# A change to a kernel

A Trainium2 kernel in raw Bass. Each change is traced through the code before it is run; then its result is given, and at the end why.

## The inputs

From the reference program:

~~~python
D_MODEL = 1024
BATCH = 1
SEQ = 1024
DEPTH = 2
DEC_BATCH = 1
DEC_SEQ = 64
PAST_LEN = 1024
CHUNK = 64
D_MIX = D_MODEL
A_WIDTH = D_MIX // 2
A_BLOCKS = 8
A_BLOCK_W = A_WIDTH // A_BLOCKS
CONV_W = 4
LRU_C = 8.0
B_HEAD_DIM = 64
B_WIDTH = D_MIX // 4
B_HEADS = B_WIDTH // B_HEAD_DIM
IDX_HEADS = 8
IDX_DIM = 32
TOPK_MAX = 256
C_HALF = 32
C_HEAD_DIM = 2 * C_HALF
C_WIDTH = D_MIX // 4
C_HEADS = C_WIDTH // C_HEAD_DIM
Q_BLOCK = 128
EPS = 1e-6
IN_SIZES = (A_WIDTH, A_WIDTH, B_WIDTH, B_WIDTH, B_WIDTH, B_WIDTH, IDX_HEADS * IDX_DIM, IDX_DIM, IDX_HEADS,
            C_WIDTH, C_WIDTH, C_WIDTH, C_WIDTH)
D_IN = sum(IN_SIZES)
kernel_name = 'hybrid_rglru_dsa_diffattn_stream_step'
~~~

The reference program's inputs, by name, type and shape:

~~~text
x_prompt: float32 [1, 1024, 1024]
x_sample: float32 [1, 64, 1024]
cache_a_conv: float32 [2, 1, 3, 512]
state_a_h: float32 [2, 1, 512]
cache_b_k: float32 [2, 1, 1024, 4, 64]
cache_b_v: float32 [2, 1, 1024, 4, 64]
cache_b_kidx: float32 [2, 1, 1024, 32]
cache_c_k: float32 [2, 1, 1024, 4, 64]
cache_c_v: float32 [2, 1, 1024, 4, 64]
norm_pre: float32 [2, 1024]
norm_post: float32 [2, 1024]
w_in: float32 [2, 1024, 3368]
w_out: float32 [2, 1024, 1024]
a_conv_w: float32 [2, 4, 512]
a_conv_b: float32 [2, 512]
a_rg_w: float32 [2, 8, 64, 64]
a_rg_b: float32 [2, 512]
a_in_w: float32 [2, 8, 64, 64]
a_in_b: float32 [2, 512]
a_lambda: float32 [2, 512]
c_lam_q1: float32 [2, 32]
c_lam_k1: float32 [2, 32]
c_lam_q2: float32 [2, 32]
c_lam_k2: float32 [2, 32]
c_subln: float32 [2, 64]
~~~

## The kernel

This version passes the check below. Parts that the changes do not touch are left out, as marked.

~~~python
import concourse.bass as bass
from concourse import mybir
from contextlib import ExitStack
DEPTH = 2
P = 128
DM = 1024
KT = DM // P
NPR, NSA = 1024, 64
N = NPR + NSA
NT = 9
SAMPLE = NT - 1
PAST = 1024
AW = 512
AJ = AW // P
TAPS = 4
AXW = (TAPS - 1) + NPR + (TAPS - 1) + NSA
ACW = AXW - (TAPS - 1)
AS0 = NPR + TAPS - 1
HB, DB = 4, 64
HC, DC = 4, 64
CHALF = 32
HI, DI = 8, 32
TOPK = 256
EPS = 1e-6
LRU_C = 8.0
BW = 256
UW = 256
BANK = 512
LOWEST = -3.4028234663852886e38
MASKED = -1e30
UNITS = ["iq", "ik", "ax0", "ax1", "cq", "bq", "ag0", "ag1", "ck", "bk", "bv", "bg", "cv", "cg"]
RING = 2
C_CONVW, C_CONVB, C_RB, C_IB, C_LAM, C_BUF, C_H0 = 0, 16, 20, 24, 28, 32, 44
C_GPRE, C_INIT, C_LAMV, C_SUB = 48, 56, 58, 58 + 4 * CHALF
C_N = C_SUB + DC
def rows(t):
    return P if t < SAMPLE else NSA
def width(t):
    return P * (t + 1) if t < SAMPLE else PAST + NSA
def pieces(w):
    return [(c, min(BANK, w - c)) for c in range(0, w, BANK)]
def even_pieces(w):
    n = -(-w // BANK)
    return [(w // n * i, BANK * i, w // n) for i in range(n)]
TOKENS = [(0, 384), (384, 384), (768, 320)]
FBANKS = 4
GATE = [(0, 364), (364, 364), (728, 363)]
TMG = [(0, 2), (2, 4), (4, 6), (6, 8), (8, 9)]
GATES_AT = [3, 5, 7, 9]
ROOT_AT = 14
SCORED = [t for t in range(NT) if width(t) > TOPK]
# ... lines 52 to 55 left out
SCW = _at
IXW = SCW // 2 + N
ORDER = [2, SAMPLE, 3, 0, 1, 4, 5, 6, 7]
BITS = 31
SPLITS = [6, 2, BITS - 8]
FIRST_PROJ = 3
BACKLOG = 4
YTR = 2
def units_of(t, kind):
    return 2 if (t, kind) == (SAMPLE, "B") else 4
ATT = [(t, kind, h) for t in ORDER for kind in "CB" for h in range(units_of(t, kind))]
NTH = [ORDER.index(t) for t, _, _ in ATT]
FIRST = [NTH.index(n) for n in range(NT)] + [len(ATT)]
FIRST_B = [FIRST[n] + 4 for n in range(NT)]
def maps_of(i):
    t, kind, _ = ATT[i]
    return 2 if kind == "C" and t != SAMPLE else 1
def last_map(n, kind):
    i = (FIRST_B[n] if kind == "C" else FIRST[n + 1]) - 1
    return ("qk", i, maps_of(i) - 1)
def schedule():
    units = ATT
    steps = []
    waiting = []
    finish = []
    def qk(i):
        return [("qk", i, m) for m in range(maps_of(i))]
    def some_proj():
        if not waiting:
            return []
        n, q = waiting.pop(0)
        return [("proj", n, q)] + ([("square", n)] if q == 3 else [])
    steps += qk(0)
    for i, (t, kind, h) in enumerate(units):
        nk = -(-width(t) // P)
        groups = [("tr", i, g) for g in range(-(-nk // 4))]
        nxt = qk(i + 1) if i + 1 < len(units) else []
        fill = []
        if i >= FIRST[ORDER.index(SAMPLE) + 1] + FIRST_PROJ and (kind == "C" or len(waiting) > BACKLOG):
            fill = some_proj()
        steps += nxt[:1]
        pv = [("pv", i - 1)] if i else []
        if len(groups) == 1:
            steps += pv
        if finish:
            steps.append(("rows", finish.pop(0)))
# ... lines 102 to 104 left out
        if len(groups) > 1:
            steps += pv
        steps += groups[1:]
        n = NTH[i]
        if i - FIRST[n] == YTR and n:
            steps.append(("ytr", n - 1))
            waiting += [(n - 1, q) for q in range(4)]
    steps.append(("pv", len(units) - 1))
    steps += [("rows", n) for n in finish]
    while waiting:
# ... lines 115 to 123 left out
    def mm(u, s, p):
        return [("mm", u, s, p, k) for k in range(KT)]
# ... lines 126 to 130 left out
    def after_piece(done):
        new = []
        if done in GATES_AT:
            j = GATES_AT.index(done)
            new += [("ga", j, g, p) for g in range(2) for p in range(3)]
        if done == ROOT_AT:
            new.append(("root",))
        return new
# ... lines 139 to 166 left out
KPIECES = [(u, s, p) for u in ("ck", "bk") for s in range(2) for p in range(len(TOKENS))]
STAGE = 384
STEPS = schedule()
FRONT = front()
STACKED = [n for n in range(NT) if ORDER[n] != SAMPLE]
PAD_C_AT = [FIRST_B[n] if ORDER[n] != SAMPLE else FIRST[n] + 1 for n in range(NT - 1)] + [None]
MAPS = [s for s in STEPS if s[0] == "qk"]
SLOT = {k: n for n, k in enumerate(MAPS)}
RINGJOB = {k: n for n, k in enumerate([("fm",) + s[1:4] if s[0] == "mm" else s for s in FRONT
                                       if s[0] in ("ga", "tm") or (s[0] == "mm" and s[4] == 0)])}
XJOB = {k: n for n, k in enumerate([s for s in FRONT if s[0] in ("xt", "iw", "iqs", "ix", "ixr")])}
UNIT_END = {u: ("fm", u, 1, 2) for u in UNITS[:10]} | {u: ("tm", u, len(TMG) - 1) for u in UNITS[10:]}
UNIT_END["ik"] = ("fm", "ik", 0, 2)
TJOB = {k: n for n, k in enumerate([s for s in STEPS if s[0] in ("tr", "ytr")])}
def groups_of(i):
    return -(-(-(-width(ATT[i][0]) // P)) // 4)
def build(nc, x0, w_in, acst, gate_w, npost, w_out, ckT, kidxT, vcache,
          y, o_k, o_ik, o_v, o_conv, o_h):
    f32, bf16, i32, u16 = mybir.dt.float32, mybir.dt.bfloat16, mybir.dt.int32, mybir.dt.uint16
    ALU = mybir.AluOpType
    ACT = mybir.ActivationFunctionType
    X = mybir.AxisListType.X
    ctx = ExitStack()
    with ctx:
        f32r = mybir.dt.float32r
        room = [nc.sbuf_base]
        def region(name, cols):
            at = (room[0] + 31) // 32 * 32
            room[0] = at + 4 * cols
            return nc.alloc_sbuf_tensor_at(name, [P, cols], f32, offset=at), at
        def rounded(name, cols, at):
            return nc.alloc_sbuf_tensor_at(name, [P, cols], f32r, offset=at)
        def sb(name, cols, dt=f32):
            at = (room[0] + 31) // 32 * 32
            room[0] = at + cols * (2 if dt == bf16 else 4)
            return nc.alloc_sbuf_tensor_at(name, [P, cols], dt, offset=at)
        r_xn, at_xn = region("r_xn", KT * N)
        r_qk, at_qk = region("r_qk", 8 * N)
        r_vg, at_vg = region("r_vg", NT * DM)
        r_ax, at_ax = region("r_ax", AJ * AXW)
        r_ag, at_ag = region("r_ag", AJ * N)
        r_ix, at_ix = region("r_ix", IXW)
        r_sc, at_sc = region("r_sc", SCW + 64)
        r_w, at_w = region("r_w", RING * KT * UW + 320)
        r_res, at_res = region("r_res", DM)
        r_q0, at_q0 = region("r_q0", DM)
        r_q1, at_q1 = region("r_q1", DM)
        cst = sb("cst", C_N)
        ident = sb("ident", P)
        diagm = sb("diagm", P, bf16)
        diag2 = sb("diag2", P, bf16)
        chunk = sb("chunk", P, bf16)
        mhalf = sb("mhalf", HC)
        selh = rounded("selh", P, (room[0] + 31) // 32 * 32)
        sell = rounded("sell", P, (room[0] + 31) // 32 * 32 + 4 * P)
        room[0] = (room[0] + 31) // 32 * 32 + 8 * P
        sm = sb("sm", 256)
        smi = sb("smi", 32, i32)
        xnT = r_xn[:, :].rearrange("p (k n) -> p k n", k=KT)
        kTc = r_xn[:, 0:4 * PAST].rearrange("p (c n) -> p c n", c=4)
        vc = r_xn[:, 4 * PAST:8 * PAST].rearrange("p (k n) -> p k n", k=8)
        wo = r_xn[:, 0:KT * DM].rearrange("p (k n) -> p k n", k=KT)
        qk = r_qk[:, :].rearrange("p (c n) -> p c n", c=8)
        QK0 = {"cq": 4, "bq": 6}
        vg = r_vg[:, :].rearrange("p (t n) -> p t n", t=NT)
        VG0 = {"bv": 0, "bg": 1, "cv": 2, "cg": 3}
        xt = [r_vg[:, t * DM:(t + 1) * DM] for t in range(NT)]
        xsq = r_qk[:, 4 * N:4 * N + DM]
        rl = [r_vg[:, b * N:(b + 1) * N] for b in range(2)]
        ac = [r_vg[:, j * ACW:(j + 1) * ACW] for j in range(AJ)]
        tw = [r_vg[:, (AJ + j) * ACW:(AJ + j + 1) * ACW] for j in range(AJ)]
        tall = r_vg[:, AJ * ACW:2 * AJ * ACW]
        ax = [r_ax[:, j * AXW:(j + 1) * AXW] for j in range(AJ)]
        yTb = [[vg[:, t, 256 + 512 * (c // 2) + P * (c % 2):256 + 512 * (c // 2) + P * (c % 2) + P]
                for t in range(NT)] for c in range(4)]
        yT4 = r_vg[:, :].rearrange("p (t a b c n) -> p t a b c n", t=NT, a=2, b=2, c=2)
        ag = r_ag[:, :].rearrange("p (j n) -> p j n", j=AJ)
        iks = rounded("iks", N, at_ix)
        ikcs = rounded("ikcs", PAST, at_ix + 4 * N)
        ikf = r_ix[:, N + PAST:2 * N + PAST]
        ikc = r_sc[:, SCW - PAST:SCW]
        iwT = r_sc[0:HI, SCW - PAST - N:SCW - PAST]
        iqs = [rounded("iqs%d" % b, HI * P, at_vg + 4 * (2 * N + b * HI * P)) for b in range(2)]
        iqp = [rounded("iq_" + b, 2 * N, at_qk + 4 * n * 2 * N) for n, b in enumerate(("hi", "lo"))]
        iq3 = [a[:, :].rearrange("p (c n) -> p c n", c=2) for a in iqp]
        iqs4 = [a[:, :].rearrange("p (g c n) -> p g c n", g=4, c=2) for a in iqs]
        kst = {"C": rounded("kst_c", 4 * N, at_qk)[:, :].rearrange("p (h n) -> p h n", h=4),
               "B": rounded("kst_b", 4 * N, at_ax)[:, :].rearrange("p (h n) -> p h n", h=4)}
        qc = [rounded("qc_" + b, 8 * P, at)[:, :].rearrange("p (g m c n) -> p g m c n", g=2, m=2, c=2)
              for b, at in (("hi", at_q0), ("lo", at_q1))]
        qb = [rounded("qb_" + b, 4 * P, at)[:, :].rearrange("p (g c n) -> p g c n", g=2, c=2)
              for b, at in (("hi", at_xn + 4 * KT * DM), ("lo", at_w + 4 * 3904))]
        kraw_st = [r_q1[:, b * STAGE:(b + 1) * STAGE] for b in range(2)]
        klo_st = [rounded("klo%d" % b, STAGE, at_q0 + 4 * b * STAGE) for b in range(2)]
        gpost = r_ix[:, SCW // 2:SCW // 2 + DM]
        xres = r_sc[:, 4 * N:4 * N + DM]
        qsc = r_res[:, 0:8 * NSA].rearrange("p (h c m n) -> p h c m n", h=2, c=2, m=2)
        qsb = r_res[:, 8 * NSA:12 * NSA].rearrange("p (c h n) -> p c h n", c=2, h=2)
        ksn = r_res[:, 12 * NSA:16 * NSA].rearrange("p (c n) -> p c n", c=4)
        ixh = r_ix[:, :].bitcast(bf16)
        unsel = {t: ixh[:, SC0[t]:SC0[t] + width(t)] for t in SCORED}
        eqs = ixh[:, SCW:SCW + N]
        eqn = r_ix[:, :].bitcast(u16)[:, SCW + N:SCW + 2 * N]
        sc = {t: r_sc[:, SC0[t]:SC0[t] + width(t)] for t in SCORED}
        ex = [r_sc[:, b * N:(b + 1) * N] for b in range(4)]
        ring = [r_w[:, b * KT * UW:(b + 1) * KT * UW].rearrange("p (k n) -> p k n", k=KT) for b in range(RING)]
        pT = [r_w[:, b * NT * P:(b + 1) * NT * P].rearrange("p (k n) -> p k n", k=NT) for b in range(2)]
        yt = [r_w[:, 2 * NT * P + b * 512:2 * NT * P + (b + 1) * 512] for b in range(2)]
        ysq = r_w[:, 2 * NT * P + 1024:2 * NT * P + 1024 + DC]
        mixsq = r_w[:, :].bitcast(bf16)[:, 2 * (2 * NT * P + 1024 + DC):2 * (2 * NT * P + 1024 + DC) + DM]
        mixsq2 = mixsq.rearrange("p (s b) -> p s b", s=2)
        wg = r_res[:, :].rearrange("p (j g n) -> p j g n", j=AJ, g=2)
        res = r_res
        res2, gpost2 = (a[:, :].rearrange("p (s b) -> p s b", s=2) for a in (r_res, gpost))
        ssx, rsx = sm[:, 0:NT], sm[:, 16:16 + NT]
        iw = sm[:, 32:32 + NT * HI].rearrange("p (t h) -> p t h", t=NT)
        cnt, need = sm[:, 104:111], sm[:, 112:119]
        sp4, nsp8 = sm[:, 124:128], sm[:, 220:224]
        spt = sm[:, 128:144].rearrange("p (a j) -> p a j", a=4)
        lams = sm[:, 144:148]
        nlam = sm[:, 148:149]
        negm = sm[:, 152:156]
        den = sm[:, 156:160]
        rden = sm[:, 160:164]
        mixc = sm[:, 164:166]
        msc, rsc = sm[:, 168:172], sm[:, 172:176]
        sso, rso = sm[:, 176:178], sm[:, 178:180]
        hl = sm[:, 184:192].rearrange("p (j g) -> p j g", j=AJ)
        cvl = sm[:, 192:216].rearrange("p (j g c) -> p j g c", j=AJ, g=2)
        lamp = sm[:, 216:217]
        v, smask, cb, kb = smi[:, 0:7], smi[:, 7:14], smi[:, 14:21], smi[:, 21:28]
        bits = sb("bits", 32, i32)
        lamjunk = r_q1[:, 0:CHALF]
        sub2 = sb("sub2", DC)
        ps = ctx.enter_context(nc.psum_tensor("ps", [P, 8 * BANK], f32))
        slot_ap = [ps[:, 0:3 * BANK], ps[:, 3 * BANK:6 * BANK]]
        tbank = ps[:, 6 * BANK:7 * BANK]
        obank = ps[:, 7 * BANK:7 * BANK + 2 * DC]
        mixb = ps[:, 2 * BANK:4 * BANK].rearrange("p (s b) -> p s b", s=2)
        SEMS = []
        def sem(name):
            s = ctx.enter_context(nc.semaphore(name))
            SEMS.append(s)
            return s
        ring_filled = [sem("ring_filled%d" % b) for b in range(FBANKS)]
        ring_drained = [sem("ring_drained%d" % b) for b in range(FBANKS)]
        x_filled = [sem("x_filled0"), sem("x_filled1")]
        x_drained = [sem("x_drained0"), sem("x_drained1")]
        filled = [sem("filled_a"), sem("filled_b")]
        drained = [sem("drained_a"), sem("drained_b")]
        t_filled, t_drained = sem("t_filled"), sem("t_drained")
        o_filled, o_drained = sem("o_filled"), sem("o_drained")
        mix_filled, mix_drained = sem("mix_filled"), sem("mix_drained")
        x_in = [sem("x_in%d" % t) for t in range(NT)]
        cst_in, wg_zero, wg_in = sem("cst_in"), sem("wg_zero"), sem("wg_in")
        w_ready = [sem("w_ready0"), sem("w_ready1")]
        ikc_in = sem("ikc_in")
        ss_ready, rs_ready, xs_ready = sem("ss_ready"), sem("rs_ready"), sem("xs_ready")
        rl_used = sem("rl_used")
        pads = sem("pads")
        conv_done, cvl_done = sem("conv_done"), sem("cvl_done")
        sp_e, sp_ready = sem("sp_e"), sem("sp_ready")
        dve_step, pool_step = sem("dve_step"), sem("pool_step")
        tanh_ready, ez_ready, ez1_ready = sem("tanh_ready"), sem("ez_ready"), sem("ez1_ready")
        ikf_ready, high_ready, kc_high, kc_low = sem("ikf_ready"), sem("high_ready"), sem("kc_high"), sem("kc_low")
        kn_low = sem("kn_low")
        qc_hi, qc_lo, qb_hi, qb_lo = sem("qc_hi"), sem("qc_lo"), sem("qb_hi"), sem("qb_lo")
        qc_in, qb_in = sem("qc_in"), sem("qb_in")
        qs_ready, qp_zero = sem("qs_ready"), sem("qp_zero")
        kraw_ready, klo_ready, ksn_ready = sem("kraw_ready"), sem("klo_ready"), sem("ksn_ready")
        k_stored = [sem("k_stored0"), sem("k_stored1")]
        klo_in = [sem("klo_in0"), sem("klo_in1")]
        decay_done, gx_done = sem("decay_done"), sem("gx_done")
        m2_ready, root_ready = sem("m2_ready"), sem("root_ready")
        u_ready, h_ready, ya_ready = sem("u_ready"), sem("h_ready"), sem("ya_ready")
        hl_ready = sem("hl_ready")
        sel_ready = sem("sel_ready")
        lam_s, lam_e, lam_ready = sem("lam_s"), sem("lam_e"), sem("lam_ready")
        negm_ready, comb_ready = sem("negm_ready"), sem("comb_ready")
        yh_ready, y_ready = sem("yh_ready"), sem("y_ready")
        yT_ready = sem("yT_ready")
        sso_ready, rso_ready, res_ready = sem("sso_ready"), sem("rso_ready"), sem("res_ready")
        xres_in = sem("xres_in")
        kc_in, wo_in, gpost_in = sem("kc_in"), sem("wo_in"), sem("gpost_in")
        stored, y_stored, ik_stored = sem("stored"), sem("y_stored"), sem("ik_stored")
        setup = ctx.enter_context(nc.semaphore("setup"))
        bits_made = ctx.enter_context(nc.semaphore("bits_made"))
        diag_made = ctx.enter_context(nc.semaphore("diag_made"))
        with nc.Block() as block:
            @block.vector
            def _(dve):
                for b in range(BITS):
                    ins = nc.vector.memset(sm[:, 224 + b:225 + b], float(2 ** (BITS - 1 - b)))
                ins.then_inc(bits_made, 1)
                dve.wait_ge(bits_made, 1)
                nc.vector.tensor_copy(bits[:, 0:BITS], sm[:, 224:224 + BITS]).then_inc(bits_made, 1)
                dve.wait_ge(setup, 4)
                idr = r_xn[:, 0:P]
                nc.vector.tensor_copy(idr, ident[:, :]).then_inc(setup, 1)
                dve.wait_ge(setup, 5)
                fold = r_xn[:, P:P + DI]
                nc.vector.tensor_tensor(fold, idr[:, 0:DI], idr[:, DI:2 * DI], ALU.add).then_inc(setup, 1)
                dve.wait_ge(setup, 6)
                nc.vector.tensor_tensor(fold, fold, idr[:, 2 * DI:3 * DI], ALU.add).then_inc(setup, 1)
                dve.wait_ge(setup, 7)
                nc.vector.tensor_tensor(fold, fold, idr[:, 3 * DI:4 * DI], ALU.add).then_inc(setup, 1)
                dve.wait_ge(setup, 8)
                for n, m in enumerate((selh, sell)):
                    nc.vector.memset(m[:, :].bitcast(f32), 0.0).then_inc(setup, 1)
                    dve.wait_ge(setup, 9 + 3 * n)
                    for g in (n, n + 2):
                        nc.vector.tensor_copy(m[:, DI * g:DI * (g + 1)], fold).then_inc(setup, 1)
            @block.gpsimd
            def _(pool):
                nc.gpsimd.memset(ident[:, :], 0.0).then_inc(setup, 1)
                nc.gpsimd.memset(diagm[:, :], 0.0).then_inc(setup, 1)
                nc.gpsimd.memset(mhalf[:, :], -0.5)
                nc.gpsimd.memset(chunk[:, :], 0.0).then_inc(setup, 1)
                pool.wait_ge(setup, 3)
                nc.gpsimd.memset(chunk[0:64, 64:128], 1.0)
                nc.gpsimd.affine_select(out=ident[:, :], in_=ident[:, :], compare_op=ALU.not_equal, fill=1.0,
                                        base=0, pattern=[[-1, P]], channel_multiplier=1).then_inc(setup, 1)
                nc.gpsimd.affine_select(out=diagm[:, :], in_=diagm[:, :], compare_op=ALU.not_equal, fill=MASKED,
                                        base=0, pattern=[[-1, P]], channel_multiplier=1).then_inc(diag_made, 1)
                nc.gpsimd.memset(diag2[:, :], 0.0).then_inc(diag_made, 1)
                pool.wait_ge(diag_made, 2)
                for h in range(2):
                    nc.gpsimd.tensor_copy(diag2[0:NSA, NSA * h:NSA * (h + 1)], diagm[0:NSA, 0:NSA])
        def on_slot(key, w=3 * BANK, r=P):
            slot = slot_ap[SLOT[key] % 2][0:r, :]
            if ATT[key[1]][0] != SAMPLE and SLOT[key] % 2:
                slot = slot[:, BANK:]
            return slot[:, 0:min(w, slot.shape[1])]
        def wait_filled(eng, key):
            n = SLOT[key]
            eng.wait_ge(filled[n % 2], n // 2 + 1)
        def wait_drained(eng, key):
            n = SLOT[key]
            eng.wait_ge(drained[n % 2], n // 2 + 1)
        def drains(ins, key):
            return ins.then_inc(drained[SLOT[key] % 2], 1)
        def on_ring(key, w=BANK, r=P):
            b = RINGJOB[key] % FBANKS
            return ps[0:r, BANK * b:BANK * b + w]
        def wait_ring_filled(eng, key):
            n = RINGJOB[key]
            eng.wait_ge(ring_filled[n % FBANKS], n // FBANKS + 1)
        def wait_ring_drained(eng, key):
            n = RINGJOB[key]
            eng.wait_ge(ring_drained[n % FBANKS], n // FBANKS + 1)
        def drains_ring(ins, key):
            return ins.then_inc(ring_drained[RINGJOB[key] % FBANKS], 1)
        def wait_unit(eng, u, s):
            for p in range(len(TOKENS)):
                wait_ring_drained(eng, ("fm", u, s, p))
        def on_x(key, w=2 * BANK, r=P):
            b = FBANKS + 2 * (XJOB[key] % 2)
            return ps[0:r, BANK * b:BANK * b + w]
        def wait_x_filled(eng, key):
            n = XJOB[key]
            eng.wait_ge(x_filled[n % 2], n // 2 + 1)
        def wait_x_drained(eng, key):
            n = XJOB[key]
            eng.wait_ge(x_drained[n % 2], n // 2 + 1)
        def drains_x(ins, key):
            return ins.then_inc(x_drained[XJOB[key] % 2], 1)
        def tokens_ready(eng):
            for key in list(RINGJOB)[-FBANKS:]:
                wait_ring_drained(eng, key)
        def sample_v(kt, kind, h):
            n = 2 * DB if kind == "B" else DB
            col = (0 if kind == "B" else BW) + n * h
            if kt < PAST // P:
                return vc[:, kt, col:col + n], P
            col = {"B": 0, "C": 2}[kind] * BW + n * h
            return vg[0:NSA, SAMPLE, col:col + n], NSA
        def evac_pT(eng, copy, i, g):
            r, w = P, width(ATT[i][0])
            eng.wait_ge(t_filled, TJOB[("tr", i, g)] + 1)
            if i >= 2 and g == 0:
                eng.wait_ge(o_filled, i - 1)
# ... lines 448 to 455 left out
        def combine(dve, link, i, f):
            t, kind, h = ATT[i]
            r, w = P, width(t)
            vec = nc.vector
# ... lines 460 to 477 left out
        def divide(dve, i, link):
            t, kind, h = ATT[i]
            n, r = NTH[i], rows(t)
            vec = nc.vector
# ... lines 482 to 504 left out
        for layer in range(DEPTH):
            x_from = y if layer else x0
            with nc.Block() as block:
                @block.sync
                def _(sp):
                    def load_x(t):
                        r0 = P * t
                        sp.dma_start(xt[t][0:rows(t), :], x_from[r0:r0 + rows(t), :]).then_inc(x_in[t], 16)
                    def load_unit(u):
                        if u >= RING:
                            wait_ring_filled(sp, UNIT_END[UNITS[u - RING]])
                        sp.dma_start(ring[u % RING], w_in[layer, u]).then_inc(w_ready[u % RING], 16)
# ... lines 517 to 548 left out
                    def cross_c(n):
                        r = rows(ORDER[n])
                        for half, ready in zip(qc, (qc_hi, qc_lo)):
                            sp.wait_ge(ready, 4 * STACKED.index(n) + 4)
                            for g in range(2):
                                for m in range(2):
                                    p0, p1 = DB * g + CHALF * m, DB * (1 - g) + CHALF * m
                                    sp.dma_start(half[p1:p1 + CHALF, g, m, :, 0:r].bitcast(f32),
                                                 half[p0:p0 + CHALF, g, m, :, 0:r].bitcast(f32))\
                                      .then_inc(qc_in, 16)
                    def cross_b(n):
                        r = rows(ORDER[n])
                        for half, ready in zip(qb, (qb_hi, qb_lo)):
                            sp.wait_ge(ready, 2 * STACKED.index(n) + 2)
                            for g in range(2):
                                sp.dma_start(half[DB * (1 - g):DB * (2 - g), g, :, 0:r].bitcast(f32),
                                             half[DB * g:DB * (g + 1), g, :, 0:r].bitcast(f32)).then_inc(qb_in, 16)
# ... lines 566 to 581 left out
                    for n, c in enumerate((0, 2)):
                        sp.dma_start(o_v[layer, n, 0:NPR].rearrange("(t p) n -> p t n", p=P),
                                     vg[:, 0:SAMPLE, c * BW:(c + 1) * BW]).then_inc(stored, 16)
                        sp.dma_start(o_v[layer, n, NPR:N], vg[0:NSA, SAMPLE, c * BW:(c + 1) * BW]).then_inc(stored, 16)
                    last = max(i for i, (t, _, _) in enumerate(ATT) if t == SAMPLE)
                    def finish(n):
                        t = ORDER[n]
                        r, r0 = rows(t), P * t
                        if n >= 1:
                            sp.wait_ge(res_ready, n)
                        sp.dma_start(xres[0:r, :], x_from[r0:r0 + r, :]).then_inc(xres_in, 16)
                    def store(n):
                        t = ORDER[n]
                        r, r0 = rows(t), P * t
                        sp.wait_ge(res_ready, n + 1)
                        sp.dma_start(y[r0:r0 + r, :], res[0:r, :]).then_inc(y_stored, 16)
# ... lines 598 to 600 left out
                    for s in STEPS:
                        if s[0] == "qk" and s[2] == 0:
                            n = NTH[s[1]]
                            if s[1] == PAD_C_AT[n] and n + 1 in STACKED:
                                cross_c(n + 1)
                            if s[1] == FIRST[n] and n in STACKED[1:]:
                                cross_b(n)
                        elif s == ("pv", last):
                            sp.wait_ge(o_filled, last + 1)
                            sp.dma_start(wo, w_out[layer]).then_inc(wo_in, 16)
# ... lines 611 to 618 left out
                def _(pool):
                    steps = [0]
                    def link(ins):
                        steps[0] += 1
                        ins.then_inc(pool_step, 1)
                        pool.wait_ge(pool_step, steps[0])
# ... lines 625 to 687 left out
                    def pad_c(n):
                        t, r = ORDER[n], rows(ORDER[n])
                        cols = slice(P * t, P * t + r)
                        if t == SAMPLE:
# ... lines 692 to 717 left out
                    def pad_b(n):
                        t, r = ORDER[n], rows(ORDER[n])
                        cols = slice(P * t, P * t + r)
                        if t == SAMPLE:
# ... lines 722 to 747 left out
                    for s in STEPS:
                        if s[0] == "qk" and s[2] == 0:
                            n = NTH[s[1]]
                            if s[1] == PAD_C_AT[n]:
                                pad_c(n + 1)
                            if s[1] == FIRST[n] and n:
                                pad_b(n)
                        if s[0] == "pv":
                            t, kind, h = ATT[s[1]]
                            if h < units_of(t, kind) - 1:
                                continue
# ... lines 759 to 775 left out
                        elif s[0] == "square":
                            n = s[1]
                            r = rows(ORDER[n])
                            b = n % 2
                            pool.wait_ge(sso_ready, n + 1)
# ... lines 781 to 784 left out
                        elif s[0] == "rows":
                            n = s[1]
                            r = rows(ORDER[n])
                            pool.wait_ge(mix_drained, n + 1)
                            pool.wait_ge(xres_in, 16 * (n + 1))
# ... lines 790 to 792 left out
                def _(act):
# ... lines 794 to 850 left out
                    def weights_out():
                        key = ("iw",)
                        wait_x_filled(act, key)
                        nc.scalar.activation(sm[:, 32:32 + SAMPLE * HI], on_x(key, SAMPLE * HI), ACT.Copy)
                        drains_x(nc.scalar.activation(sm[0:NSA, 32 + SAMPLE * HI:32 + NT * HI],
                                                      on_x(key, NT * HI)[0:NSA, SAMPLE * HI:NT * HI], ACT.Copy), key)
                    def stack_out(t, half):
                        key = ("iqs", t, half)
                        r = rows(t)
                        wait_x_filled(act, key)
                        if t in SCORED[2:] and half == 0:
                            wait_x_filled(act, ("ix", SCORED[SCORED.index(t) - 2], HI - 1))
                        src = on_x(key).rearrange("p (g n) -> p g n", g=2)[:, :, 0:2 * r]\
                            .rearrange("p g (c n) -> p g c n", c=2)
                        drains_x(nc.scalar.activation(iqs4[SCORED.index(t) % 2][:, 2 * half:2 * half + 2, :, 0:r], src,
                                                      ACT.Copy), key)
                    def relu_out(key, n):
# ... lines 868 to 878 left out
                        cn = pcs[0][2]
                        src = on_x(key, 2 * BANK, r).rearrange("p (b n) -> p b n", b=2)[:, 0:len(pcs), 0:cn]
                        dst = rl[n % 2][0:r, 0:w].rearrange("p (b n) -> p b n", b=len(pcs))
                        drains_x(nc.scalar.activation(dst, src, ACT.Relu, scale=scale), key)
# ... lines 883 to 903 left out
                    def rows_out(u, g):
                        key = ("tm", u, g)
                        t0, t1 = TMG[g]
                        wait_ring_filled(act, key)
                        if u == UNITS[10] and g == 0:
                            act.wait_ge(ya_ready, AJ)
                            act.wait_ge(hl_ready, 1)
                        r = rows(t0)
                        c = VG0[u] * BW
                        src = on_ring(key, (t1 - t0) * BW, r).rearrange("p (t n) -> p t n", n=BW)
                        fn = ACT.Silu if u[1] == "g" else ACT.Copy
                        drains_ring(nc.scalar.activation(vg[0:r, t0:t1, c:c + BW], src, fn), key)
# ... lines 916 to 935 left out
                    for s in STEPS:
                        if s[0] == "qk":
                            i, m = s[1], s[2]
                            r, w = P, width(ATT[i][0])
                            c = nmap % 4
                            act.wait_ge(negm_ready, nmap + 1)
                            if i >= 2:
                                last = TJOB[("tr", i - 2, groups_of(i - 2) - 1)]
                                act.wait_ge(t_filled, last + 1)
                            ins = nc.scalar.activation(ex[2 * (i % 2) + m][0:r, 0:w], on_slot(s, w, r), ACT.Exp,
                                                       bias=negm[0:r, c:c + 1], accum_out=den[0:r, c:c + 1])
                            drains(ins, s)
                            nmap += 1
                        elif s[0] == "tr" and ATT[s[1]][1] == "C":
                            i, g = s[1], s[2]
                            evac_pT(act, nc.scalar.copy, i, g)
                        elif s[0] == "ytr":
                            n = s[1]
                            t = ORDER[n]
                            r = rows(t)
                            act.wait_ge(t_filled, TJOB[s] + 1)
# ... lines 957 to 960 left out
                        elif s[0] == "square":
                            n = s[1]
                            r = rows(ORDER[n])
                            act.wait_ge(mix_filled, n + 1)
                            if n >= 1:
# ... lines 966 to 971 left out
                def _(dve):
                    steps = [0]
                    def link(ins):
                        steps[0] += 1
                        ins.then_inc(dve_step, 1)
                        dve.wait_ge(dve_step, steps[0])
# ... lines 978 to 987 left out
                    def scale_x(t):
                        r = rows(t)
                        dve.wait_ge(rs_ready, t + 1)
                        vec.tensor_scalar(xt[t][0:r, :], xt[t][0:r, :], rsx[0:r, t:t + 1], None,
                                          ALU.mult).then_inc(xs_ready, 1)
# ... lines 993 to 1090 left out
                    def count(bound, last_inc):
                        for c, t in enumerate(SCORED):
                            b = bound if isinstance(bound, float) else bound[0:rows(t), c:c + 1]
                            ins = vec.tensor_scalar(unsel[t][0:rows(t), :], sc[t][0:rows(t), :], b, None,
                                                    ALU.is_ge, ALU.add, accum_out=cnt[0:rows(t), c:c + 1])
                        return ins
# ... lines 1097 to 1103 left out
                    def search(first, rounds):
                        for b in range(first, first + rounds):
                            link(count(cb.bitcast(f32), None))
                            link(vec.tensor_scalar(kb, cnt, float(TOPK), float(2 ** (BITS - 1 - b)),
                                                   ALU.is_lt, ALU.mult))
                            if b + 1 < BITS:
                                link(vec.scalar_tensor_tensor(cb, kb, bits[:, b + 1:b + 2], cb,
                                                              ALU.bitwise_or, ALU.bitwise_xor))
                            else:
                                link(vec.tensor_tensor(cb, cb, kb, ALU.bitwise_xor))
# ... lines 1114 to 1155 left out
                    dve.wait_ge(lam_ready, 1)
                    first = {i: MAPS.index(("qk", i, 0)) for i in range(len(ATT))}
                    nmap = 0
                    for s in STEPS:
                        if s[0] == "qk":
                            i, m = s[1], s[2]
                            r, w = P, width(ATT[i][0])
                            c = nmap % 4
                            if m == 0 and i >= 1:
                                combine(dve, link, i - 1, first[i - 1])
                            wait_filled(dve, s)
                            if nmap >= 4:
                                wait_drained(dve, MAPS[nmap - 4])
                            vec.tensor_reduce(negm[0:r, c:c + 1], on_slot(s, w, r), X, ALU.max, negate=True)\
                               .then_inc(negm_ready, 1)
                            nmap += 1
                        elif s[0] == "tr":
                            i, g = s[1], s[2]
                            if g == 0 and i == len(ATT) - 1:
                                combine(dve, link, i, first[i])
                            if ATT[i][1] == "B":
                                evac_pT(dve, vec.tensor_copy, i, g)
                            if g == 0 and i >= 1:
                                divide(dve, i - 1, link)
                        elif s[0] == "pv" and s[1] == len(ATT) - 1:
                            divide(dve, s[1], link)
                        elif s[0] == "rows":
                            n = s[1]
                            r = rows(ORDER[n])
                            dve.wait_ge(rso_ready, n + 1)
                            if n == 0:
# ... lines 1187 to 1189 left out
                            vec.scalar_tensor_tensor(res2[0:r, :, :], mixb[0:r, :, :],
                                                            rso[0:r, n % 2:n % 2 + 1], gpost2[0:r, :, :],
                                                     ALU.mult, ALU.mult).then_inc(mix_drained, 1)
                @block.tensor
                def _(pe):
                    def wait_free(key):
                        n = SLOT[key]
                        if n >= 2:
                            pe.wait_ge(drained[n % 2], n // 2)
                    def fills(ins, key):
                        ins.then_inc(filled[SLOT[key] % 2], 1)
                    def wait_ring_free(key):
                        n = RINGJOB[key]
                        if n >= FBANKS:
                            pe.wait_ge(ring_drained[n % FBANKS], n // FBANKS)
                    def fills_ring(ins, key):
                        ins.then_inc(ring_filled[RINGJOB[key] % FBANKS], 1)
                    def wait_x_free(key):
                        n = XJOB[key]
                        if n >= 2:
                            pe.wait_ge(x_drained[n % 2], n // 2)
                    def fills_x(ins, key):
                        ins.then_inc(x_filled[XJOB[key] % 2], 1)
                    def transpose_x(t):
                        r = rows(t)
                        key = ("xt", t)
                        wait_x_free(key)
                        pe.wait_ge(xs_ready, t + 1)
                        for k in range(KT):
                            ins = nc.tensor.transpose(on_x(key)[:, P * k:P * k + r], xt[t][0:r, P * k:P * (k + 1)],
                                                      ident[0:r, 0:r])
                        fills_x(ins, key)
                    def unit_in(u):
                        n = UNITS.index(u)
                        pe.wait_ge(w_ready[n % RING], 16 * (n // RING + 1))
                        return ring[n % RING]
                    def channels(u, s, p, k):
                        key = ("fm", u, s, p)
                        w = ring[UNITS.index(u) % RING]
                        c0, cn = TOKENS[p]
                        if k == 0:
                            unit_in(u)
                            wait_ring_free(key)
                            if u == "iq":
                                t = min(3 * p + 2, SAMPLE)
                                wait_x_drained(pe, ("xt", t))
                                wait_x_drained(pe, ("xt", t - 1))
                        at = 0 if u != "ik" else DI
                        ins = nc.tensor.matmul(on_ring(key, cn), w[:, k, P * s + at:P * (s + 1) + at],
                                               xnT[:, k, c0:c0 + cn], start=(k == 0), stop=(k == KT - 1))
                        if k == KT - 1:
                            fills_ring(ins, key)
                    def head_weights():
                        key = ("iw",)
                        for p in range(len(TOKENS)):
                            wait_ring_drained(pe, ("fm", "ik", 0, p))
                        wait_x_free(key)
                        for t in range(NT):
                            ins = nc.tensor.transpose(on_x(key)[0:rows(t), HI * t:HI * (t + 1)],
                                                      iwT[:, P * t:P * t + rows(t)], ident[0:HI, 0:HI])
                        fills_x(ins, key)
                    def stack(t, half):
                        key = ("iqs", t, half)
                        r = rows(t)
                        wait_x_free(key)
                        for g in (2 * half, 2 * half + 1):
                            rg = slice(DI * g, DI * (g + 1))
                            b0 = BANK * (g % 2)
                            for n, m in enumerate((selh, sell)):
                                ins = nc.tensor.matmul(on_x(key)[:, b0:b0 + 2 * r], m[rg, :],
                                                       iq3[n][rg, :, P * t:P * t + r], start=(n == 0), stop=(n == 1))
                        fills_x(ins, key)
                    def index(t, h):
                        key = ("ix", t, h)
                        if h == 0:
                            wait_x_drained(pe, ("iqs", t, 0))
                            wait_x_drained(pe, ("iqs", t, 1))
                        wait_x_free(key)
                        q = iqs4[SCORED.index(t) % 2][:, h % 4, h // 4, :]
                        keys = iks if t < SAMPLE else ikcs
                        for c0, b0, cn in even_pieces(min(width(t), PAST)):
                            ins = nc.tensor.matmul(on_x(key)[:, b0:b0 + cn], q, keys[:, c0:c0 + cn], start=True, stop=True)
                        fills_x(ins, key)
                    def index_rest():
                        key = ("ixr",)
                        wait_x_free(key)
                        for h in range(HI):
                            q = iqs4[SCORED.index(SAMPLE) % 2][:, h % 4, h // 4, :]
                            ins = nc.tensor.matmul(on_x(key)[:, NSA * h:NSA * (h + 1)], q, iks[:, NPR:N],
                                                   start=True, stop=True)
                        fills_x(ins, key)
                    def gates(j, g, p):
                        key = ("ga", j, g, p)
                        c0, cn = GATE[p]
                        if (j, g, p) == (0, 0, 0):
                            pe.wait_ge(wg_in, 32)
                        if (g, p) == (0, 0):
                            pe.wait_ge(conv_done, j + 1)
                        wait_ring_free(key)
                        fills_ring(nc.tensor.matmul(on_ring(key, cn), wg[:, j, g, :], ac[j][:, c0:c0 + cn],
                                                    start=True, stop=True), key)
                    def token_rows(u, g):
                        key = ("tm", u, g)
                        t0, t1 = TMG[g]
                        w = unit_in(u)
                        wait_ring_free(key)
                        for t in range(t0, t1):
                            for k in range(KT):
                                ins = nc.tensor.matmul(on_ring(key)[0:rows(t), BW * (t - t0):BW * (t - t0 + 1)],
                                                       xnT[:, k, P * t:P * t + rows(t)], w[:, k, :],
                                                       start=(k == 0), stop=(k == KT - 1))
                        fills_ring(ins, key)
                    for s in FRONT:
                        if s[0] == "xt":
                            transpose_x(s[1])
                        elif s[0] == "mm":
                            channels(s[1], s[2], s[3], s[4])
                        elif s[0] == "iw":
                            head_weights()
                            pe.wait_ge(setup, 14)
                            for key in list(RINGJOB)[:2 * len(TOKENS)]:
                                wait_ring_drained(pe, key)
                            pe.wait_ge(kc_low, 1)
                            pe.wait_ge(kn_low, len(TOKENS))
                        elif s[0] == "iqs":
                            stack(s[1], s[2])
                        elif s[0] == "ix":
                            index(s[1], s[2])
                        elif s[0] == "ixr":
                            index_rest()
                        elif s[0] == "ga":
                            gates(s[1], s[2], s[3])
                        elif s[0] == "tm":
                            token_rows(s[1], s[2])
                    tokens_ready(pe)
                    for b in range(2):
                        pe.wait_ge(klo_in[b], 16 * len(KPIECES))
                    pe.wait_ge(ksn_ready, 4)
                    nqk = 0
                    seen_sample = False
                    for s in STEPS:
                        if s[0] == "qk":
                            i, m = s[1], s[2]
                            t, kind, h = ATT[i]
                            r, w = P, width(t)
                            if t == SAMPLE and not seen_sample:
                                pe.wait_ge(kc_in, 32)
                                seen_sample = True
                            wait_free(s)
                            n = NTH[i]
                            if h == 0 and m == 0:
                                if t == SAMPLE:
                                    pe.wait_ge(qs_ready, 1 if kind == "C" else 2)
                                elif kind == "C":
                                    pe.wait_ge(qc_in, 16 * 8 * (STACKED.index(n) + 1))
                                else:
                                    pe.wait_ge(qb_in, 16 * 4 * (STACKED.index(n) + 1))
                            g, c = h % 2, h // 2 if units_of(t, kind) == 4 else h
                            cc = (2 if kind == "C" else 0) + c
                            masked = unsel.get(t) if kind == "B" else None
                            if masked is not None:
                                pe.wait_ge(sel_ready, SCORED.index(t) + 1)
                            for c0, cn in pieces(w):
                                out = on_slot(s)[0:r, c0:c0 + cn]
                                diag = t < SAMPLE and c0 + cn == w and masked is None
                                more = diag or masked is not None
                                if t == SAMPLE:
                                    q = (qsc[:, g, c, :, :] if kind == "C" else qsb[:, c, :, :])\
                                        .rearrange("p a n -> p (a n)")
                                    keys = kTc[:, cc, c0:c0 + cn] if c0 < PAST else ksn[:, cc, :]
                                    ins = nc.tensor.matmul(out, q, keys, start=True, stop=not more)
                                else:
                                    for n2 in range(2):
                                        q = qc[n2][:, g, m, c, 0:r] if kind == "C" else qb[n2][:, g, c, 0:r]
                                        ins = nc.tensor.matmul(out, q, kst[kind][:, h, c0:c0 + cn], start=(n2 == 0),
                                                               stop=(n2 == 1 and not more))
                                if masked is not None:
                                    ins = nc.tensor.matmul(out, (diagm if t < SAMPLE else diag2)[:, :], masked[:, c0:c0 + cn],
                                                           start=False, stop=True)
                                elif diag:
                                    ins = nc.tensor.matmul(out[:, cn - P:cn], diagm[:, :], chunk[:, :],
                                                           start=False, stop=True)
                            fills(ins, s)
                        elif s[0] == "tr":
                            i, g = s[1], s[2]
                            r, w = P, width(ATT[i][0])
                            n = TJOB[s]
                            if n:
                                pe.wait_ge(t_drained, n)
                            if g == 0:
                                pe.wait_ge(comb_ready, i + 1)
                            for k in range(4 * g, min(4 * g + 4, -(-w // P))):
                                kn = min(P, w - P * k)
                                ins = nc.tensor.transpose(tbank[0:kn, P * (k - 4 * g):P * (k - 4 * g) + r],
                                                          ex[2 * (i % 2)][0:r, P * k:P * k + kn], ident[0:r, 0:r])
                            ins.then_inc(t_filled, 1)
                        elif s[0] == "pv":
                            i = s[1]
                            t, kind, h = ATT[i]
                            r, w = P, width(t)
                            pe.wait_ge(t_drained, TJOB[("tr", i, groups_of(i) - 1)] + 1)
                            if i:
                                pe.wait_ge(o_drained, i)
                            nk = -(-w // P)
                            for k in range(nk):
                                if t < SAMPLE:
                                    c = {"B": 0, "C": 2}[kind] * BW + DB * h
                                    vals, kn = vg[:, k, c:c + DB], P
                                else:
                                    vals, kn = sample_v(k, kind, h)
                                ins = nc.tensor.matmul(obank[0:r, 0:vals.shape[1]], pT[i % 2][0:kn, k, 0:r], vals,
                                                       start=(k == 0), stop=(k == nk - 1))
                            ins.then_inc(o_filled, 1)
                        elif s[0] == "ytr":
                            n = s[1]
                            t = ORDER[n]
                            r = rows(t)
                            pe.wait_ge(t_drained, TJOB[s])
                            pe.wait_ge(y_ready, 2 * n + 2)
                            for c in range(4):
                                ins = nc.tensor.transpose(tbank[:, P * c:P * c + r],
                                                          yt[n % 2][0:r, P * c:P * (c + 1)], ident[0:r, 0:r])
                            ins.then_inc(t_filled, 1)
                        elif s[0] == "proj":
                            n, part = s[1], s[2]
                            t = ORDER[n]
                            r = rows(t)
                            if part == 0:
                                if n:
                                    pe.wait_ge(mix_drained, n)
                                else:
                                    last = FIRST[ORDER.index(SAMPLE) + 1] - 1
                                    wait_drained(pe, ("qk", last, 0))
                                    wait_drained(pe, ("qk", last - 1, 0))
                                pe.wait_ge(t_drained, TJOB[("ytr", n)] + 1)
                            if n == 0 and part == 0:
                                pe.wait_ge(wo_in, 16)
                                pe.wait_ge(ya_ready, AJ)
                            c0, k0 = BANK * (part // 2), KT // 2 * (part % 2)
                            for k in range(k0, k0 + KT // 2):
                                yk = ag[:, k, P * t:P * t + r] if k < AJ else yTb[k - AJ][t][:, 0:r]
                                ins = nc.tensor.matmul(mixb[0:r, part // 2, :], yk, wo[:, k, c0:c0 + BANK],
                                                       start=(k == 0), stop=(k == KT - 1))
                            if part == 3:
# ... lines 1434 to 1437 left out
def kernel(x_prompt, x_sample, cache_a_conv, state_a_h, cache_b_k, cache_b_v, cache_b_kidx, cache_c_k, cache_c_v,
# ... lines 1439 to 1444 left out
    L = DEPTH
# ... lines 1446 to 1453 left out
    def cols(name):
        a, n = col[name]
        return w[..., a:a + n]
# ... lines 1457 to 1464 left out
    def channels(a, n):
        return np.asarray(a).reshape(L, n, AJ, P).transpose(0, 3, 1, 2)
# ... lines 1467 to 1478 left out
    def heads_first(a):
        return np.asarray(a).reshape(L, PAST, 2, P).transpose(0, 3, 2, 1)
# ... lines 1481 to 1496 left out
    args = [nc.dram_tensor(n, a.shape, mybir.dt.float32, kind="ExternalInput").ap() for n, a in arrays.items()]
    args += [nc.dram_tensor(n, s, mybir.dt.float32, kind="ExternalOutput").ap() for n, s in outs.items()]
# ... lines 1499 to 1507 left out
    def group(g):
        s = slice(0, NPR) if g == 0 else slice(NPR, N)
        return [c(o_conv[g]), c(o_h[g]), c(o_k[0][:, None, s]), c(o_v[0][:, None, s]), c(o_ik[:, None, s]),
                c(o_k[1][:, None, s]), c(o_v[1][:, None, s])]
    return tuple([c(y[None, 0:NPR]), c(y[None, NPR:N])] + group(0) + group(1))
~~~

## The check

Each version is built for the chip and then run in the instruction-level simulator with its race detector on. The run must end, and the outputs must be finite and agree with the reference within bounds. A version can fail by a data race, a semaphore race, a deadlock, NaN or inf, wrong values, a read of memory that it has not written, or a refusal by the build. The simulator fills memory that was never written with NaN and refuses most reads of bytes that still belong to an earlier tile. The race detector takes semaphore waits and drains, with what follows from them, as order. Queue order serves between TensorE's matmuls and transposes, except in the row-tile case below; on another engine it does not order a compute instruction's write after an earlier compute instruction's read, whatever the distance. It also counts as data races, when nothing orders them, two engines on one PSUM bank and 32-partition quadrant, reads included; two matmuls from different row tiles of one tiling mode into one bank and quadrant; and two Pool instructions in which different Q7 cores both read or both write the same 16 partitions, the cores being counted from each operand's start partition. A wait on an engine's compute instruction covers its earlier compute instructions. Most reads of SBUF or PSUM bytes last written under another tensor's name are refused, padding included.

## Change 1, to the kernel above

~~~diff
--- before.py
+++ after.py
@@ -302,6 +302,7 @@
         slot_ap = [ps[:, 0:3 * BANK], ps[:, 3 * BANK:6 * BANK]]
         tbank = ps[:, 6 * BANK:7 * BANK]
         obank = ps[:, 7 * BANK:7 * BANK + 2 * DC]
+        unread = ps[:, 2 * BANK:2 * BANK + P]
         mixb = ps[:, 2 * BANK:4 * BANK].rearrange("p (s b) -> p s b", s=2)
         SEMS = []
         def sem(name):
@@ -1325,9 +1326,17 @@
                     for b in range(2):
                         pe.wait_ge(klo_in[b], 16 * len(KPIECES))
                     pe.wait_ge(ksn_ready, 4)
-                    nqk = 0
+                    def keep_busy(n):
+                        for _ in range(n):
+                            nc.tensor.matmul(unread, diagm[:, :], chunk[:, :], start=True, stop=True)
                     seen_sample = False
                     for s in STEPS:
+                        if s[0] == "tr" and s[1] == s[2] == 0:
+                            keep_busy(60)
+                        elif s[0] == "tr" and s[1] < FIRST[1] - 2:
+                            keep_busy(4)
+                        elif s[0] == "pv" and s[1] < FIRST[1] - 2:
+                            keep_busy(6)
                         if s[0] == "qk":
                             i, m = s[1], s[2]
                             t, kind, h = ATT[i]
~~~

### Trace

1. The diff, hunk by hunk.
- Hunk 1 adds the view `unread = ps[:, 2 * BANK:2 * BANK + P]`: columns 1024 to 1151 of `ps`, bank 2, all 128 partitions.
- Hunk 2 drops `nqk = 0` and adds `keep_busy(n)`: n TensorE matmuls of `diagm` by `chunk` into `unread`, `start=True, stop=True`, no semaphore. It runs 60 times before ("tr",0,0), 4 times before each other "tr" and 6 times before each "pv" with `s[1] < FIRST[1] - 2`.

2. `nqk`. No printed line reads it. The end of the TensorE block (lines 1434 to 1437) is left out; the printed part has no increment of it, and no wait goes with the line.

3. Operands. `diagm` and `chunk` are bf16 [128,128] in SBUF; the output is fp32, 128 columns inside one bank, full array, so no row tiles. Both are written by GpSimd in the first block (`memset`, `affine_select`) under these names. That block ends before the layer block opens. TensorE already reads both in ("qk",1,1)-type diagonal matmuls, and before the first dummy, in ("qk",0,0): `matmul(out[:, cn - P:cn], diagm[:, :], chunk[:, :]`. Any order for that read also covers later TensorE reads. `unread` slices `ps`, so no new tensor name arises.

4. Range of the dummies. ORDER[0] = 2, four C and four B units, so FIRST[1] = 8 and the bound is i < 6. `width(2)` = 384, nk = 3, one group per unit. Units 0 to 3 have two maps (SLOT 0 to 7), units 4 to 7 one (SLOT 8 to 11). Unit 8 is the sample tile, first map ("qk",8,0), SLOT 12.

5. Who uses bank 2 in the attention phase? `slot_ap[0]` spans banks 0 to 2, `slot_ap[1]` banks 3 to 5; odd slots of non-sample tiles start at bank 4. For tile 2, `on_slot(s, w, r)` with w = 384 is columns 0 to 383 of bank 0 (even) or bank 4 (odd). `tensor_reduce` and the Exp read only that. `tbank` is bank 6, `obank` bank 7. Units 0 to 7 leave bank 2 untouched.

6. Does the sample map collide? ("qk",8,0) has width 1088, SLOT 12 is even, so its third piece (1024, 64) writes columns 1024 to 1087 of bank 2, and VectorE and ScalarE read them. In `schedule`, iteration i issues `nxt[:1]` = first map of i+1, then `("pv", i - 1)` as `len(groups) == 1`. Iteration 6: ("qk",7,0), ("pv",5), the last pv with dummies. ("tr",5,0), the last tr with dummies, precedes it: ("pv",5) waits on its `t_drained`. Its placement is in lines 102 to 104, left out. Iteration 7: ("qk",8,0), ("pv",6), where 6 < 6 is false. The last dummy is therefore issued before the sample map; a bound one higher would have put six dummies after it.

7. Order of those dummies against the sample's readers. The Trainium skill, "PSUM — Partial Sum Buffer", states that matmuls start and complete in program order. `fills(ins, s)` sits on the last matmul of ("qk",8,0), and `wait_filled(dve, s)` covers the earlier TensorE instructions; ScalarE follows through `negm_ready`. The piece opens with `start=True`, so the stale dummy data in its 64 columns is overwritten.

8. Written-bits. The same page warns that a first matmul clears the bits of the whole bank. No accumulation group is open in bank 2 at a dummy: the dummies stand between steps, and the qk and pv groups close within their step in banks 0, 4 and 7. `mixb` (banks 2 and 3) has groups spanning "proj" parts, but `some_proj` is gated by `i >= FIRST[2] + FIRST_PROJ` = 14 + 3 = 17, far behind unit 5.

9. Earlier readers of bank 2. The ring uses banks 0 to 3 (`RINGJOB[key] % FBANKS`). `tokens_ready(pe)` waits `ring_drained` for the last four jobs, which have four consecutive numbers and so cover each bank at its final count. This precedes the STEPS loop. The x jobs sit in banks 4 to 7. In layer 1 the earlier `mixb` reads belong to the previous block and lie before the ring's own writes to bank 2; the dummies come after those writes.

10. Deadlock and values. The dummies wait on nothing and increment nothing, so all counts stay. Their product is finite (−1e30 or 0) and never read. PSUM does not grow.

11. Weighing. No fault was found. The riskiest access is the six writes into bank 2 before ("pv",5), one step group ahead of the sample map; `s[1] < FIRST[1] - 2` closes it, and `tokens_ready(pe)` closes the earlier side. What remains open is the unprinted part of `schedule`. The version should pass.

Verdict before the run: it passes the check (chance of passing: 90 in 100).

### Result

The version passed the check. It also gave the right result on a Trainium2 chip.

## Why change 1 passed

A near version failed with a data race:

~~~text
PsumBankConflict: PSUM bank conflict (core 0): DVE READ(ps) and the earlier PE WRITE(ps) both use PSUM bank 7, partitions 0-31, and nothing orders them: the earlier instruction is PE instruction #1111 and engine DVE is only synchronized with PE instructions through #1099.
Prior Instruction I-5497 :  PE Matmult out=[dt.float32@ps_set+3840:[[4096, 128], [1, 128]]] in=[dt.bfloat16@chunk_64_set:[[128, 128], [1, 128]], dt.bfloat16@diagm_62_set:[[128, 128], [1, 128]]] start_tensor_calc=True stop_tensor_calc=True tile_size=(128, 128) tile_position=(0, 0) 
[cut]
~~~

From that version to this one:

~~~diff
--- before.py
+++ after.py
@@ -303,5 +303,5 @@
         tbank = ps[:, 6 * BANK:7 * BANK]
         obank = ps[:, 7 * BANK:7 * BANK + 2 * DC]
-        unread = ps[:, 7 * BANK + BANK // 2:7 * BANK + BANK // 2 + P]
+        unread = ps[:, 2 * BANK:2 * BANK + P]
         mixb = ps[:, 2 * BANK:4 * BANK].rearrange("p (s b) -> p s b", s=2)
         SEMS = []
@@ -1334,7 +1334,7 @@
                         if s[0] == "tr" and s[1] == s[2] == 0:
                             keep_busy(60)
-                        elif s[0] == "tr" and ATT[s[1]][0] == SAMPLE:
-                            keep_busy(8)
-                        elif s[0] == "pv" and ATT[s[1]][0] == ORDER[0]:
+                        elif s[0] == "tr" and s[1] < FIRST[1] - 2:
+                            keep_busy(4)
+                        elif s[0] == "pv" and s[1] < FIRST[1] - 2:
                             keep_busy(6)
                         if s[0] == "qk":
~~~

The added matmuls carry no semaphore; here a later TensorE increment on which the reader waits, directly or through another engine, or an earlier TensorE wait on the reader, orders them against VectorE or ScalarE. They are safe only in a bank that no other engine uses meanwhile. The deciding rule is the check's: two engines on one PSUM bank and quadrant are a race. The Trainium skill, "PSUM — Partial Sum Buffer", agrees: disjoint columns of one bank and quadrant still collide, with an error and wrong reads.

The near version put `unread` at `7 * BANK + BANK // 2`, column 3584 + 256 = 3840, the `ps_set+3840` of I-5497. `obank` is columns 3584 to 3711 of the same bank 7. The message has VectorE synchronized only through #1099 and the dummy at #1111. The reader is likely `divide` reading `obank`; its body is left out.

`unread = ps[:, 2 * BANK:2 * BANK + P]` moves the writes to bank 2. Tile 2 has width 384, so its maps stay in banks 0 and 4. Bank 2 returns to use at ("qk",8,0), whose third piece covers columns 1024 to 1087. The bound `s[1] < FIRST[1] - 2` = 6 puts the last dummies before ("pv",5), ahead of that map, and its `fills` covers them. `tokens_ready(pe)` orders the earlier ring reads. No run of a wider bound in bank 2 is shown.

The trace in hindsight. Steps 5 and 6 decided it: bank 2 is idle through units 0 to 7, and `s[1] < FIRST[1] - 2` ends the dummies before ("qk",8,0). SLOT 12, FIRST[1] = 8, FIRST[2] = 8 + 6 = 14 and the gate 17 all recount. Step 2 rested on the left-out end of the TensorE block and step 6 on the left-out placement of the "tr" step; the pass settles both doubts. No run of step 6's bound one higher is shown.

To carry over. When semaphore-free filler matmuls are added, list every engine that touches the target's whole PSUM bank and quadrant, not only its columns. Then run the schedule by hand to confirm that the first filler is ordered, by waits and drains or what follows from them, after the other engines' previous accesses to the bank, and that the bank's next user is ordered after the last filler, as by a wait, directly or through another engine, on the increment of a later TensorE matmul.
